# Expert loop: down projection evacuated in two halves with its semaphores recounted, and weight, output-row and small-vector loads reordered across the queues

A Trainium2 kernel in raw Bass, reviewed for correctness before it was run.

## The reference

~~~python
import math
import jax, jax.numpy as jnp
from jax import lax
import numpy as np
D_MODEL = 1024
BATCH = 1
SEQ = 1024
DEPTH = 1
DSA_HEADS = D_MODEL // 128
DSA_HEAD_DIM = 64
DSA_LATENT = D_MODEL // 8
IDX_HEADS = 4
IDX_DIM = 32
TOPK_MAX = 256
DIFF_HEADS = D_MODEL // 256
DIFF_QK_DIM = 64
DIFF_V_DIM = 2 * DIFF_QK_DIM
DSA_OUT = DSA_HEADS * DSA_HEAD_DIM
DIFF_OUT = DIFF_HEADS * DIFF_V_DIM
MIX_WIDTH = DSA_OUT + DIFF_OUT
IN_SPLITS = (DSA_HEADS * DSA_HEAD_DIM,
             DSA_LATENT,
             IDX_HEADS * IDX_DIM,
             IDX_DIM,
             IDX_HEADS,
             DIFF_HEADS * 2 * DIFF_QK_DIM,
             DIFF_HEADS * 2 * DIFF_QK_DIM,
             DIFF_HEADS * DIFF_V_DIM)
IN_WIDTH = sum(IN_SPLITS)
Q_BLOCK = 128
N_GROUPS = 4
EXPERTS_PER_GROUP = 8
N_EXPERTS = N_GROUPS * EXPERTS_PER_GROUP
EXPERT_TOPK = 2
D_EXPERT = D_MODEL // 4
EPS = 1e-6
kernel_name = "hybrid_dsa_diffattn_hmoe_block"
def rms_norm(x, g):
    xf = x.astype(jnp.float32)
    y = xf * lax.rsqrt(jnp.mean(xf * xf, axis=-1, keepdims=True) + EPS)
    return (y * g.astype(jnp.float32)).astype(x.dtype)
def alibi_slopes(n):
    return jnp.asarray([2.0 ** (-8.0 * (i + 1) / n) for i in range(n)], dtype=jnp.float32)
def lambda_init(layer):
    return 0.8 - 0.6 * math.exp(-0.3 * layer)
def to_blocks(a):
    b, s = a.shape[:2]
    a = a.reshape((b, s // Q_BLOCK, Q_BLOCK) + a.shape[2:])
    return jnp.moveaxis(a, 1, 0)
def from_blocks(a):
    a = jnp.moveaxis(a, 0, 1)
    return a.reshape((a.shape[0], -1) + a.shape[3:])
def dsa_attention(q, c_kv, q_idx, k_idx, w_idx, w_uk, w_uv, slopes):
    L = q.shape[1]
    n_blocks = L // Q_BLOCK
    topk = min(TOPK_MAX, L // 4)
    key_pos = jnp.arange(L)
    q_abs = jnp.einsum('bshd,hcd->bshc', q, w_uk)
    scale = DSA_HEAD_DIM ** -0.5
    idx_scale = IDX_DIM ** -0.5
    def block(args):
        blk, qa, qi, wi = args
        q_pos = blk * Q_BLOCK + jnp.arange(Q_BLOCK)
        causal = key_pos[None, :] <= q_pos[:, None]
        rel = jax.nn.relu(jnp.einsum('bqhd,bsd->bqhs', qi, k_idx) * idx_scale)
        score = jnp.einsum('bqhs,bqh->bqs', rel, wi)
        score = jnp.where(causal[None], score, -jnp.inf)
        _, sel = lax.top_k(score, topk)
        kv_sel = jax.vmap(lambda ck, i: ck[i])(c_kv, sel)
        s = jnp.einsum('bqhc,bqkc->bqhk', qa, kv_sel).astype(jnp.float32) * scale
        dist = (q_pos[None, :, None] - sel).astype(jnp.float32)
        s = s - slopes[None, None, :, None] * dist[:, :, None, :]
        s = jnp.where((dist >= 0)[:, :, None, :], s, -jnp.inf)
        p = jax.nn.softmax(s, axis=-1).astype(kv_sel.dtype)
        o_lat = jnp.einsum('bqhk,bqkc->bqhc', p, kv_sel)
        return jnp.einsum('bqhc,hcd->bqhd', o_lat, w_uv)
    out = lax.map(block, (jnp.arange(n_blocks), to_blocks(q_abs), to_blocks(q_idx), to_blocks(w_idx)))
    return from_blocks(out)
def diff_attention(q, k, v, lam, lam_init, sub_g, slopes):
    L = q.shape[1]
    n_blocks = L // Q_BLOCK
    key_pos = jnp.arange(L)
    scale = DIFF_QK_DIM ** -0.5
    def block(args):
        blk, qb = args
        q_pos = blk * Q_BLOCK + jnp.arange(Q_BLOCK)
        dist = (q_pos[:, None] - key_pos[None, :]).astype(jnp.float32)
        s = jnp.einsum('bqhmd,bshmd->bhmqs', qb, k).astype(jnp.float32) * scale
        s = s - slopes[None, :, None, None, None] * dist
        s = jnp.where(dist >= 0, s, -jnp.inf)
        p = jax.nn.softmax(s, axis=-1)
        a = p[:, :, 0] - lam * p[:, :, 1]
        return jnp.einsum('bhqs,bshe->bqhe', a.astype(v.dtype), v)
    o = from_blocks(lax.map(block, (jnp.arange(n_blocks), to_blocks(q))))
    return rms_norm(o, sub_g) * (1.0 - lam_init)
def hier_moe(h, w_group, b_group, w_router, b_router, w_gate, w_up, w_down):
    T = h.shape[0]
    g_logits = jnp.dot(h, w_group).astype(jnp.float32) + b_group.astype(jnp.float32)
    g_prob = jax.nn.softmax(g_logits, axis=-1)
    g_sel = jnp.argmax(g_logits, axis=-1)
    p_g = jnp.take_along_axis(g_prob, g_sel[:, None], axis=-1)
    e_logits = (jnp.dot(h, w_router).astype(jnp.float32) + b_router.astype(jnp.float32))
    e_logits = e_logits.reshape(T, N_GROUPS, EXPERTS_PER_GROUP)
    e_logits = jnp.take_along_axis(e_logits, g_sel[:, None, None], axis=1)[:, 0]
    top_v, top_i = lax.top_k(e_logits, EXPERT_TOPK)
    top_w = jax.nn.softmax(top_v, axis=-1) * p_g
    eid = g_sel[:, None] * EXPERTS_PER_GROUP + top_i
    gates = jnp.sum(jax.nn.one_hot(eid, N_EXPERTS, dtype=jnp.float32) * top_w[..., None], axis=1)
    gates = gates.astype(h.dtype)
    y = jnp.zeros_like(h)
    for e in range(N_EXPERTS):
        hid = jax.nn.silu(jnp.dot(h, w_gate[e])) * jnp.dot(h, w_up[e])
        y = y + gates[:, e:e + 1] * jnp.dot(hid, w_down[e])
    return y
def setup_inputs(seed: int = 0) -> dict:
    key = jax.random.key(seed)
    ks = jax.random.split(key, 26)
    f32 = jnp.float32
    D = D_MODEL
    def nrm(k, shape, std):
        return jax.random.normal(k, shape, f32) * std
    def gain(k, shape):
        return 1.0 + 0.05 * jax.random.normal(k, shape, f32)
    return {
        "x": nrm(ks[0], (BATCH, SEQ, D), 1.0),
        "c": nrm(ks[1], (BATCH, D), 1.0),
        "w_ada": nrm(ks[2], (DEPTH, D, 6 * D), 0.5 * D ** -0.5),
        "b_ada": nrm(ks[3], (DEPTH, 6 * D), 0.02),
        "g_attn": gain(ks[4], (DEPTH, D)),
        "w_in": nrm(ks[5], (DEPTH, D, IN_WIDTH), D ** -0.5),
        "g_kv": gain(ks[6], (DEPTH, DSA_LATENT)),
        "w_uk": nrm(ks[7], (DEPTH, DSA_HEADS, DSA_LATENT, DSA_HEAD_DIM), DSA_LATENT ** -0.5),
        "w_uv": nrm(ks[8], (DEPTH, DSA_HEADS, DSA_LATENT, DSA_HEAD_DIM), DSA_LATENT ** -0.5),
        "lam_q1": nrm(ks[9], (DEPTH, DIFF_QK_DIM), 0.1),
        "lam_k1": nrm(ks[10], (DEPTH, DIFF_QK_DIM), 0.1),
        "lam_q2": nrm(ks[11], (DEPTH, DIFF_QK_DIM), 0.1),
        "lam_k2": nrm(ks[12], (DEPTH, DIFF_QK_DIM), 0.1),
        "g_sub": gain(ks[13], (DEPTH, DIFF_V_DIM)),
        "w_out": nrm(ks[14], (DEPTH, MIX_WIDTH, D), MIX_WIDTH ** -0.5),
        "g_moe": gain(ks[15], (DEPTH, D)),
        "w_group": nrm(ks[16], (DEPTH, D, N_GROUPS), D ** -0.5),
        "b_group": nrm(ks[17], (DEPTH, N_GROUPS), 0.01),
        "w_router": nrm(ks[18], (DEPTH, D, N_EXPERTS), D ** -0.5),
        "b_router": nrm(ks[19], (DEPTH, N_EXPERTS), 0.01),
        "w_gate": nrm(ks[20], (DEPTH, N_EXPERTS, D, D_EXPERT), D ** -0.5),
        "w_up": nrm(ks[21], (DEPTH, N_EXPERTS, D, D_EXPERT), D ** -0.5),
        "w_down": nrm(ks[22], (DEPTH, N_EXPERTS, D_EXPERT, D), D_EXPERT ** -0.5),
        "g_final": gain(ks[23], (D,)),
    }
def reference(x, c, w_ada, b_ada, g_attn, w_in, g_kv, w_uk, w_uv, lam_q1, lam_k1, lam_q2, lam_k2,
              g_sub, w_out, g_moe, w_group, b_group, w_router, b_router, w_gate, w_up, w_down, g_final):
    B, S, D = x.shape
    dsa_slopes = alibi_slopes(DSA_HEADS)
    diff_slopes = alibi_slopes(DIFF_HEADS)
    split_pts = list(np.cumsum(IN_SPLITS)[:-1])
    c_act = jax.nn.silu(c)
    for l in range(DEPTH):
        mod = jnp.dot(c_act, w_ada[l]) + b_ada[l]
        shift_a, scale_a, gate_a, shift_m, scale_m, gate_m = jnp.split(mod, 6, axis=-1)
        h = rms_norm(x, g_attn[l]) * (1.0 + scale_a[:, None]) + shift_a[:, None]
        proj = jnp.dot(h, w_in[l])
        dq, dlat, iq, ik, iw, fq, fk, fv = jnp.split(proj, split_pts, axis=-1)
        dq = dq.reshape(B, S, DSA_HEADS, DSA_HEAD_DIM)
        dlat = rms_norm(dlat, g_kv[l])
        iq = iq.reshape(B, S, IDX_HEADS, IDX_DIM)
        iw = iw * (IDX_HEADS ** -0.5)
        fq = fq.reshape(B, S, DIFF_HEADS, 2, DIFF_QK_DIM)
        fk = fk.reshape(B, S, DIFF_HEADS, 2, DIFF_QK_DIM)
        fv = fv.reshape(B, S, DIFF_HEADS, DIFF_V_DIM)
        o_dsa = dsa_attention(dq, dlat, iq, ik, iw, w_uk[l], w_uv[l], dsa_slopes)
        lam0 = lambda_init(l)
        lam = (jnp.exp(jnp.sum(lam_q1[l].astype(jnp.float32) * lam_k1[l].astype(jnp.float32)))
               - jnp.exp(jnp.sum(lam_q2[l].astype(jnp.float32) * lam_k2[l].astype(jnp.float32)))
               + lam0)
        o_diff = diff_attention(fq, fk, fv, lam, lam0, g_sub[l], diff_slopes)
        o = jnp.concatenate([o_dsa.reshape(B, S, DSA_OUT), o_diff.reshape(B, S, DIFF_OUT)], axis=-1)
        x = x + gate_a[:, None] * jnp.dot(o, w_out[l])
        h = rms_norm(x, g_moe[l]) * (1.0 + scale_m[:, None]) + shift_m[:, None]
        y = hier_moe(h.reshape(B * S, D), w_group[l], b_group[l], w_router[l], b_router[l],
                     w_gate[l], w_up[l], w_down[l]).reshape(B, S, D)
        x = x + gate_m[:, None] * y
    return rms_norm(x, g_final)
_drawn_inputs = setup_inputs
def setup_inputs(seed=0):
    import zlib
    import numpy as np
    out = dict(_drawn_inputs(seed))
    spreads = {}
    factors = {'g_kv': 7.386,
     'lam_q1': 8.0,
     'lam_k1': 8.0,
     'lam_k2': 43.744,
     'g_sub': 5.134,
     'g_moe': 3.457,
     'b_group': 8.0,
     'b_router': 8.0,
     'lam_q2': 8.0}
    for name, (base, spread) in spreads.items():
        noise = np.random.default_rng([zlib.crc32(name.encode()), seed]).standard_normal(out[name].shape)
        drawn = base * np.exp(spread * noise) if base else spread * noise
        out[name] = __import__('jax').numpy.asarray(drawn.astype(out[name].dtype))
    for name, factor in factors.items():
        out[name] = (out[name] * factor).astype(out[name].dtype)
    return out
~~~

## The kernel before

This version passed the check below.

Parts that the change does not touch are left out, as marked.

~~~python
import math
from contextlib import ExitStack
import concourse.bass as bass
from concourse import mybir
F32 = mybir.dt.float32
I32 = mybir.dt.int32
U32 = mybir.dt.uint32
BF16 = mybir.dt.bfloat16
ALU = mybir.AluOpType
ACT = mybir.ActivationFunctionType
AX_X = mybir.AxisListType.X
P = 128
BANK = 512
def tile_at(i):
    return ("diff", "dsa")[i // 32], i % 4, 7 - i // 4 % 8
def groups_of(i):
    kind, _, t = tile_at(i)
    step = 4 if kind == "diff" else 2
    return [(b, min(b + step, t + 1)) for b in range(0, t + 1, step)]
def half_bank(p):
    return p if p < 8 else p % 4
def behind(p):
# ... lines 23 to 31 left out
THIRD = third_groups()
# ... lines 33 to 36 left out
def hybrid_layer(nc, x, c, w_ada, b_ada, g_attn, w_in, g_kv, w_uk, w_uv, lam_q1, lam_k1, lam_q2, lam_k2,
                 g_sub, w_out, g_moe, w_group, b_group, w_router, b_router, w_gate, w_up, w_down, g_final, out):
    _, S, D = x.shape
    T = S // P
    KC = D // P
    _, NH, LAT, DH = w_uk.shape
    DV = g_sub.shape[1]
    QD = lam_q1.shape[1]
    NG = w_group.shape[2]
    NE = w_router.shape[2]
    EPG = NE // NG
    NR = NG + NE
    DE = w_gate.shape[3]
    IH = 4
    ID = 32
    OFF_LAT = NH * DH
    OFF_FQ = OFF_LAT + LAT + IH * ID + ID + IH
    NIDX = OFF_FQ - OFF_LAT
    DIFF = (w_in.shape[2] - OFF_FQ) // 3
    NDIFF = DIFF // DV
    TOPK = min(256, S // 4)
    T0 = TOPK // P
    EPS = 1e-6
    LAM0 = 0.8 - 0.6 * math.exp(0.0)
    NEG = -1e30
    LOW = -3.0e38
    FIXED = 0
    CAPS = [10, 5, 4, 4, 4, 4] + [3] * 7 + [2] * 9 + [1] * 10
    SEQ = [25, 26, 5, 23, 3, 12, 31, 14, 29, 20, 0, 7, 9, 16, 17, 6, 27, 4, 28, 19, 21, 8, 13, 11, 18, 30, 1, 10, 2, 24, 22, 15]
    ROWS = 32
    RING = 6
    NOV = 30
    SPILLED = 6
    EARLY = 4
    IN_X = 2
    CHUNKS = [a for a in SEQ for _ in range(CAPS[a])]
    NSTEP = len(CHUNKS) // 4
    NT = NSTEP + NOV
    MODC = 2 * KC
    NROW = 6 * D // BANK - 4
    HALVES = 2 * (3 * DIFF + NH * DH) // P
    KV = NH + T
    SLABS = [8, 9, 12, 13] + list(range(8)) + [10, 11, 14, 15]
    KV_FROM = 10
    UNITS = 4
    NA = 2 * UNITS * T
    GROUPS = [0]
# ... lines 84 to 104 left out
    SCW = at
    NS = len(sel_tiles)
    ONACT = 2
    ONDVE = NS - ONACT
    h2_dram = nc.dram_tensor("h2_rows", [S, D], F32, kind="Internal").ap()
    mod_dram = nc.dram_tensor("modulation_row", [1, NROW * BANK], F32, kind="Internal").ap()
    x2_dram = nc.dram_tensor("residual_rows", [SPILLED * P, D], F32, kind="Internal").ap()
    y_dram = nc.dram_tensor("expert_rows", [2 * S, D], F32, kind="Internal").ap()
    ctx = ExitStack()
    with ctx:
        def sb(name, shape, dt=F32):
            return ctx.enter_context(nc.sbuf_tensor(name, shape, dt))
        def sem(name):
            return ctx.enter_context(nc.semaphore(name))
# ... lines 119 to 131 left out
        HT = sb("HT", [P, KC, S])
        QKV = sb("QKV", [P, 6 * 4096])
        X = sb("X", [P, 8192])
        SC = sb("SC", [P, SCW])
        BIAS = sb("BIAS", [P, 3, S])
        R = sb("R", [P, S])
# ... lines 138 to 189 left out
        PS = ctx.enter_context(nc.psum_tensor("PS", [P, 8, BANK], F32))
# ... lines 191 to 193 left out
        WI = QKV[:, 4 * 4096:4 * 4096 + KC * NIDX].rearrange("p (j n) -> p j n", j=KC)
# ... lines 195 to 197 left out
        WIK = QKV[:, 5 * 4096:5 * 4096 + KC * P].rearrange("p (j n) -> p j n", j=KC)
        WD = QKV[:, 5 * 4096 + 1024:5 * 4096 + 1024 + KC * (LAT + IH)].rearrange("p (j n) -> p j n", j=KC)
        XT = X[:, :].rearrange("p (t d) -> p t d", t=T)
# ... lines 201 to 203 left out
        RL = X[:, 3 * S:5 * S].rearrange("p (a n) -> p a n", a=2)
        WS = X[:, 5 * S:7 * S].rearrange("p (a j n) -> p a j n", a=2, j=KC)
# ... lines 206 to 209 left out
        HF = HT[:, :, :].rearrange("p k n -> p (k n)")
        sc_buf = [X[:, 2 * S * n:2 * S * (n + 1)].rearrange("p (m n) -> p m n", m=2) for n in range(4)]
        PT = [a.rearrange("p (g n) -> p g n", g=4) for a in (HF[:, 0:2048], QKV[:, 5 * 4096:5 * 4096 + 2048])]
# ... lines 213 to 278 left out
        oh_done, route_done = sem("oh_done"), sem("route_done")
        gu_in = [sem(f"gu_in{i}") for i in range(RING)]
        dn_in = [sem(f"dn_in{i}") for i in range(RING)]
        xg_in = [sem(f"xg_in{i}") for i in range(2)]
        y_out = [sem(f"y_out{i}") for i in range(2)]
        idx_done, t_ps, t_sb, gu_ps, sg_done, hid_done, ht_ps, ht_sb, dn_ps, y_sb, rows_out = (
            sem(n) for n in ("idx_done", "t_ps", "t_sb", "gu_ps", "sg_done", "hid_done", "ht_ps",
                             "ht_sb", "dn_ps", "y_sb", "rows_out"))
        yg_in = [sem(f"yg_in{i}") for i in range(T)]
        cb_done, fin_sq, fin_done, fin_out, diag_done, mix_ps = (
# ... lines 289 to 292 left out
        WGU = [w.rearrange("p (g c n) -> p c g n", g=2, c=KC) for w in gu_at]
        WDN = [w.rearrange("p (c n) -> p c n", c=2) for w in dn_at]
        xg = [HF[:, 1024 * i:1024 * (i + 1)] for i in range(2)]
        hgT = [HF[:, 2048 + 1024 * i:3072 + 1024 * i] for i in range(2)]
        ysb = [HF[:, 4096 + 1024 * i:5120 + 1024 * i] for i in range(2)]
        sg = [HF[:, 6144 + 256 * i:6400 + 256 * i] for i in range(2)]
        hh_done, x2_half = sem("hh_done"), sem("x2_half")
# ... lines 300 to 311 left out
        chosen, tally = (BIAS[:, 0, T * NE * i:T * NE * (i + 1)].rearrange("p (t e) -> p t e", t=T) for i in range(2))
        em, fell, gk = BIAS[:, 0, 512:512 + NE], BIAS[:, 0, 544:544 + NE], BIAS[:, 0, 576:576 + NG]
        past_row, slot_row = BIAS[:, 0, 640:768], BIAS[:, 0, 768:896]
        iota_last, iota_128, iota_1 = gkv[:, :], gsub[:, 0:NOV + 1], gsub[:, 64:64 + NOV]
        def by_slot(a, bits):
            return a.bitcast(BF16).rearrange("p (k t n) -> p k t n", k=2, n=bits)
# ... lines 318 to 332 left out
        def gate_up_load(sp, e, b):
            for dst, src in ((gu_at[b][:, 0:2048], wg_d), (gu_at[b][:, 2048:4096], wu_d)):
                sp.dma_start(dst, src[bass.ds(e, 1)].rearrange("o p n -> (o p) n")).then_inc(gu_in[b], 16)
        def down_load(sp, e, b):
            sp.dma_start(dn_at[b], wd_d[bass.ds(e, 1)].rearrange("o p n -> (o p) n")).then_inc(dn_in[b], 16)
        eid_done = sem("eid_done")
# ... lines 339 to 348 left out
        def _(sp):
            sp.dma_start(vrows[0:MODC, :], b_ada[0, 0:2 * D].rearrange("(j p) -> j p", p=P)).then_inc(vec_in, 16)
            for i, v in enumerate((c, g_attn)):
                sp.dma_start(vrows[MODC + KC * i:MODC + KC * (i + 1), :], v[0].rearrange("(j p) -> j p", p=P)
                             ).then_inc(vec_in, 16)
# ... lines 354 to 363 left out
                             ).then_inc(ada_in[i % 4], 16)
            def b_load(r):
                sp.dma_start(brow[:, r % 2, :], b_ada[:, BANK * (4 + r):BANK * (5 + r)]).then_inc(b_in[r % 2], 16)
            def slab_load(i):
                at = P * SLABS[i] + (OFF_FQ - NH * DH if SLABS[i] >= 4 else 0)
                if i >= 2:
                    sp.wait_ge(pj_ps, 2 * (i - 1))
                sp.dma_start(WS[:, i % 2], win_d[:, :, at:at + P]).then_inc(ws_in[i % 2], 16)
            for i in range(4):
                ada_pair(i)
                if i == 0:
                    sp.dma_start(WI, win_d[:, :, OFF_LAT:OFF_FQ]).then_inc(wi_in, 16)
            for r in range(2):
                b_load(r)
            for i in range(4):
                sp.wait_ge(part_ps, i + 1)
                ada_load(4 + i)
                if i == 1:
                    sp.wait_ge(xt_ps, 2 * KC)
                    for n in range(2):
                        slab_load(n)
            for r in range(NROW):
                if r + 4 < NROW:
                    sp.wait_ge(arow_ps, r + 1)
                    ada_load(8 + r)
# ... lines 389 to 395 left out
            for i in range(4, HALVES // 2):
                slab_load(i)
            sp.dma_start(wgr[:, :, 0:NG], w_group[0].rearrange("(j p) n -> p j n", p=P)).then_inc(wgr_in, 16)
            sp.dma_start(wgr[:, :, NG:NR], w_router[0].rearrange("(j p) n -> p j n", p=P)).then_inc(wgr_in, 16)
            sp.wait_ge(qk_done, NA)
            sp.dma_start(wo, w_out[0].rearrange("(k p) n -> p k n", p=P)).then_inc(wo_in, 16)
            for i in range(4):
                sp.wait_ge(row_out[i], 4 * NROW)
            for i, src in enumerate((mod_dram[0, D:2 * D], mod_dram[0, 2 * D:3 * D], g_moe[0])):
                sp.dma_start(mrows[KC * i:KC * (i + 1), :], src.rearrange("(j p) -> j p", p=P)).then_inc(mrow_in, 16)
                sp.dma_start(modc[:, i, :], src.rearrange("(p c) -> p c", c=KC)).then_inc(mrow_in, 16)
            sp.wait_ge(pv_done, GROUPS[NA // 2])
            sp.dma_start(gate_row, mod_dram[:, 0:D].partition_broadcast(P).rearrange("p o n -> p (o n)")
                         ).then_inc(vec_in, 16)
            sp.wait_ge(pv_done, GROUPS[NA])
            for t in range(T):
                sp.dma_start(XT[:, t, :], x_d[t]).then_inc(x_in[min(t, 1)], 16)
            def store_h2(t):
                sp.wait_ge(h2_done, t + 1)
                sp.dma_start(h2_dram[P * t:P * (t + 1), :], h2[:, t % 2, :]).then_inc(h2_out[t % 2], 16)
            def expert_of(w):
                sp.wait_ge(eid_done, 1)
                return sp.value_load(eid[0:1, SEQ[w]:SEQ[w] + 1], min_val=0, max_val=NE - 1)
            def freed(n):
                return [w for w in range(RING, NE) if last_use[w - RING] == n]
            for t in range(SPILLED):
                if t == EARLY + 1:
                    for w in range(IN_X):
                        gate_up_load(sp, expert_of(w), w)
                        down_load(sp, expert_of(w), w)
                sp.wait_ge(x2_half, 2 * t + 2)
                sp.dma_start(x2_dram[P * t:P * (t + 1), :], XT[:, t, :]).then_inc(x2_out, 16)
                store_h2(t)
            sp.wait_ge(x2_out, 16 * SPILLED)
            sp.wait_ge(h2T_ps, 2 * SPILLED)
            for w in range(IN_X, RING):
                if w == IN_X + 1:
                    sp.wait_ge(op_ps, 2 * T)
                elif w == IN_X + 2:
                    for t in range(SPILLED, T):
                        store_h2(t)
                elif w == RING - 1:
                    for i in range(2):
                        sp.wait_ge(h2_out[i], 16 * (T // 2))
                    sp.wait_ge(route_done, 1)
                    sp.dma_start(out_row, mod_dram[:, 3 * D:4 * D].partition_broadcast(P).rearrange("p o n -> p (o n)")
                                 ).then_inc(out_row_in, 16)
                    for i in range(2):
                        sp.wait_ge(xg_in[i], 16)
                gate_up_load(sp, expert_of(w), w)
                down_load(sp, expert_of(w), w)
            for n in range(NSTEP + 1):
                if n < NSTEP:
                    sp.wait_ge(gu_ps, n + 1)
                    for w in freed(n):
                        gate_up_load(sp, expert_of(w), w % RING)
                if n >= 1:
                    sp.wait_ge(dn_ps, n)
                    for w in freed(n - 1):
                        down_load(sp, expert_of(w), w % RING)
                    if n - 1 == last_use[max(range(IN_X, NE, RING))]:
                        for t in range(SPILLED):
                            sp.dma_start(XT[:, t, :], x2_dram[P * t:P * (t + 1), :]).then_inc(x2_back, 16)
            sp.wait_ge(route_done, 2)
            n_ov = sp.value_load(ovi[0:1, NOV:NOV + 1], min_val=0, max_val=NOV)
            def overflow_load(j, b):
                e = sp.value_load(ovi[0:1, bass.ds(j, 1)], min_val=0, max_val=NE - 1)
                gate_up_load(sp, e, b)
                down_load(sp, e, b)
            with sp.If(n_ov > 0):
                sp.wait_ge(ov_list, 2)
                for j in range(2):
                    with sp.If(n_ov > j):
                        overflow_load(j, j)
                with sp.Fori(0, NOV // 2) as i:
                    for b in range(2):
                        with sp.If(n_ov > 2 * i + b):
                            sp.wait_ge(y_sb, 2 * i + (NSTEP + b + 1))
                            settle(sp)
                            with sp.If(n_ov > 2 * i + (b + 2)):
                                overflow_load(2 * i + (b + 2), b)
            sp.wait_ge(rows_out, 1)
            for t in range(T):
                for k in range(2):
                    row = S * k + P * t
                    sp.dma_start(yg[t][k], y_dram[row:row + P, :]).then_inc(yg_in[t], 16)
            for t in range(T):
                sp.wait_ge(fin_done, t + 1)
                sp.dma_start(out[0, P * t:P * (t + 1), :], XT[:, t, :]).then_inc(fin_out, 16)
            sp.wait_ge(fin_out, 16 * T)
        @block.gpsimd
        def _(pool):
# ... lines 488 to 529 left out
            rstd(T, T, LAT).then_inc(rstd_done, 1)
            for i, t in enumerate(sel_tiles):
                pool.wait_ge(ix_acc, IH * (i + 1))
                diag = SC[:, sc_off[t] + P * t:sc_off[t] + P * (t + 1)]
                pool.affine_select(out=diag, in_=diag, compare_op=ALU.is_ge, fill=LOW, base=0,
                                   pattern=[[-1, P]], channel_multiplier=1).then_inc(ix_mask, 1)
            def o_scale(h):
# ... lines 537 to 545 left out
                pool.tensor_tensor(orstd[:, b, :], orstd[:, b, :], neghalf[:, 0:4], ALU.pow).then_inc(o_rstd, 1)
            for i, t in enumerate(sel_tiles):
                w = P * (t + 1)
                sc = SC[:, sc_off[t]:sc_off[t] + w]
# ... lines 550 to 554 left out
            for h in range(NA // 8):
                o_scale(h)
            for t in range(T):
                pool.wait_ge(x2_sq, t + 1)
                rstd(2 * T + t, 1, D).then_inc(rstd_done, 1)
            def gather(n):
                if n >= 2:
                    pool.wait_ge(t_ps, n - 1)
                pool.indirect_dma_start(out=xg[n % 2], out_offset=None, in_=h2_dram,
                                        in_offset=bass.IndirectOffsetOnAxis(ap=lst[:, n:n + 1].bitcast(U32), axis=0),
                                        bounds_check=S - 1, oob_is_err=False).then_inc(xg_in[n % 2], 16)
            def scatter(n):
                pool.wait_ge(y_sb, n + 1)
                pool.indirect_dma_start(out=y_dram, out_offset=bass.IndirectOffsetOnAxis(
                                            ap=dst_rows[:, n:n + 1].bitcast(U32), axis=0), in_=ysb[n % 2], in_offset=None,
                                        bounds_check=2 * S - 1, oob_is_err=False).then_inc(y_out[n % 2], 16)
            def overflow_rows(n, i, b):
                ob = over(b)
                pool.wait_ge(t_ps, n - 1)
                pool.tensor_copy(idx[:, b:b + 1], lst[:, bass.ds(n, 1)]).then_inc(idx_done, 1)
                pool.tensor_copy(idx[:, b + 2:b + 3], dst_rows[:, bass.ds(n, 1)]).then_inc(idx_done, 1)
                pool.wait_ge(idx_done, 4 * i + 2 * (b + 1))
                settle(pool)
                pool.indirect_dma_start(out=xg[ob], out_offset=None, in_=h2_dram,
                                        in_offset=bass.IndirectOffsetOnAxis(ap=idx[:, b:b + 1].bitcast(U32), axis=0),
                                        bounds_check=S - 1, oob_is_err=False).then_inc(xg_in[ob], 16)
                pool.wait_ge(y_sb, n + 1)
                settle(pool)
                pool.indirect_dma_start(out=y_dram, out_offset=bass.IndirectOffsetOnAxis(
                                            ap=idx[:, b + 2:b + 3].bitcast(U32), axis=0), in_=ysb[ob], in_offset=None,
                                        bounds_check=2 * S - 1, oob_is_err=False).then_inc(y_out[ob], 16)
                pool.wait_ge(y_out[ob], i * 16 + 16 * (uses(ob) + 1))
            pool.wait_ge(route_done, 1)
            for i in range(2):
                pool.wait_ge(h2_out[i], 16 * (T // 2))
            for n in range(4):
                gather(n)
            pool.wait_ge(route_done, 2)
            for n in range(NSTEP):
# ... lines 594 to 600 left out
                    for b in range(2):
                        with pool.If(n_ov > 2 * i + b):
                            overflow_rows(2 * i + (NSTEP + b), i, b)
                            settle(pool)
            for b in range(2):
                pool.wait_ge(y_out[b], 16 * uses(b))
            pool.sem_inc(rows_out, 1)
            for t in range(T):
                pool.wait_ge(fin_sq, t + 1)
                rstd(3 * T + t, 1, D).then_inc(rstd_done, 1)
        @block.scalar
        def _(act):
            act.dma_start(gkv[:, :], g_kv.partition_broadcast(P).rearrange("p o n -> p (o n)")).then_inc(small_in, 16)
            act.dma_start(gsub[:, :], g_sub.partition_broadcast(P).rearrange("p o n -> p (o n)")).then_inc(small_in, 16)
            for i, v in enumerate((lam_q1, lam_k1, lam_q2, lam_k2)):
                act.dma_start(lamv[:, i, :], v.partition_broadcast(P).rearrange("p o n -> p (o n)")
                              ).then_inc(small_in, 16)
            act.dma_start(bgr[:, 0:NG], b_group.partition_broadcast(P).rearrange("p o n -> p (o n)")
                          ).then_inc(small_in, 16)
            act.dma_start(bgr[:, NG:NR], b_router.partition_broadcast(P).rearrange("p o n -> p (o n)")
                          ).then_inc(small_in, 16)
            act.wait_ge(cols_sb, 1)
            act.activation(cexp[:, :], cols[:, MODC:MODC + KC], ACT.Exp, scale=-1.0).then_inc(cexp_done, 1)
            for t in range(T):
                act.wait_ge(x_in[t // 2], 16)
                if t:
                    act.wait_ge(sq_done, t)
                act.activation(BIAS[:, 2, :], XT[:, t, :], ACT.Square, accum_out=ss[:, t:t + 1]).then_inc(sq_done, 1)
            for g in range(2 * KC):
                half, j = g // KC, g % KC
                if g not in xt_on_dve:
                    act.wait_ge(xt_ps, g + 1)
                    act.activation(HT[:, j, BANK * half:BANK * (half + 1)], PS[:, g % 4, :], ACT.Copy).then_inc(xt_act, 1)
# ... lines 634 to 724 left out
            def square(h):
# ... lines 726 to 728 left out
                for k in range(4):
                    if h or k:
                        act.wait_ge(o_square, 4 * h + k)
                    act.activation(osq, PS[:, 6 + h % 2, P * k:P * (k + 1)], ACT.Square,
# ... lines 733 to 746 left out
            for i in range(NA):
                n = len(groups_of(i))
                for j in range(min(n, 2)):
                    if not on_dve(GROUPS[i] + j):
                        keep_turned(i, j)
                if 7 <= i < NA // 2 + 4 and i % 4 == 3:
# ... lines 753 to 755 left out
                for j in range(2, n):
                    if not on_dve(GROUPS[i] + j):
                        keep_turned(i, j)
                    if i + 3 < NA and j < 4:
# ... lines 760 to 787 left out
            def ev_t(e, b):
                act.wait_ge(t_ps, e + 1)
                if not isinstance(e, int) or e >= 2:
                    act.wait_ge(gu_ps, e - 1)
                for c_ in range(KC // 2):
                    at = slice(P * c_, P * (c_ + 1))
                    end = act.activation(hgT[b][:, at], PS[:, 0, at], ACT.Identity, bias=modc[:, 0, c_:c_ + 1],
                                         scale=gm[:, c_:c_ + 1])
                end.then_inc(t_sb, 1)
            def ev_sg(e, b):
                act.wait_ge(gu_ps, e + 1)
                if not isinstance(e, int) or e >= 2:
                    act.wait_ge(hid_done, e - 1)
                act.activation(sg[b], PS[:, 2 + b, 0:DE], ACT.Sigmoid).then_inc(sg_done, 1)
            def ev_h(e, b):
                act.wait_ge(ht_ps, e + 1)
                if not isinstance(e, int) or e >= 2:
                    act.wait_ge(dn_ps, e - 1)
                act.activation(hidT[b], PS[:, 4 + 3 * b, 0:DE], ACT.Copy).then_inc(ht_sb, 1)
            ev_t(0, 0)
            ev_sg(0, 0)
            ev_t(1, 1)
            for n in range(NSTEP):
                ev_h(n, n % 2)
                if n + 1 < NSTEP:
                    ev_sg(n + 1, (n + 1) % 2)
                if n + 2 < NSTEP:
                    ev_t(n + 2, n % 2)
            act.wait_ge(route_done, 2)
            n_ov = act.value_load(ovi[0:1, NOV:NOV + 1], min_val=0, max_val=NOV)
            with act.If(n_ov > 0):
                with act.Fori(0, NOV // 2) as i:
                    for b in range(2):
                        with act.If(n_ov > 2 * i + b):
# ... lines 822 to 824 left out
                            ev_h(n, over(b))
            act.dma_start(gfin, g_final.partition_broadcast(P)).then_inc(act_in, 16)
            for i, t in enumerate(mixed):
                for k in range(2):
                    act.activation(diag[:, i, k, :], ident[:, :], ACT.Copy, scale=rt[:, 5 + k, t:t + 1]
# ... lines 830 to 842 left out
        def _(dve):
# ... lines 844 to 883 left out
            for i in range(4):
# ... lines 885 to 888 left out
                if i == 0:
                    for g in xt_on_dve[2:]:
                        keep_x(g)
                a, b = slice(2 * i, 2 * i + 2), slice(KC + 2 * i, KC + 2 * i + 2)
                dve.wait_ge(ada_done, i + 1)
                dve.tensor_tensor(mod[:, a], PS[:, 7, 4 * i:4 * i + 2], cols[:, a], ALU.add).then_inc(mod_done, 1)
# ... lines 895 to 901 left out
                for j in (2 * i, 2 * i + 1):
                    if j not in aff_on_act:
                        dve.tensor_scalar(HT[:, j, :], HT[:, j, :], sc1[:, j:j + 1], mod[:, j:j + 1], ALU.mult, ALU.add
                                          ).then_inc(aff_dve, 1)
            dve.wait_ge(small_in, 16 * 8)
            for i in range(2):
                dve.tensor_tensor_reduce(lamv[:, 2 * i, :], lamv[:, 2 * i, :], lamv[:, 2 * i + 1, :], 1.0, 0.0,
                                         ALU.mult, ALU.add, lam2[:, i:i + 1]).then_inc(lam_ready, 1)
            link(dve.tensor_scalar(gsub[:, :], gsub[:, :], (1.0 - LAM0) * DV ** 0.5, None, ALU.mult))
            for r in range(NROW):
                dve.wait_ge(ada_in[r % 4], 16 * (r // 4 + 3))
# ... lines 913 to 920 left out
            for t in range(T):
                dve.scalar_tensor_tensor(out=ckv[:, LAT * t:LAT * (t + 1)], in0=ckv[:, LAT * t:LAT * (t + 1)],
                                         scalar=ss[:, T + t:T + t + 1], in1=gkv[:, :], op0=ALU.mult, op1=ALU.mult
                                         ).then_inc(ckv_done, 1)
            dve.wait_ge(lat_sb, 2 * T)
# ... lines 926 to 1087 left out
            dve.wait_ge(cols_ps, 3)
            dve.tensor_tensor(bgr[:, :], bgr[:, :], PS[:, 7, 0:NR], ALU.add).then_inc(wgr_ready, 1)
            dve.tensor_tensor(wgr[:, :, :], wgr[:, :, :], gcol[:, :].unsqueeze(2).to_broadcast([P, KC, NR]), ALU.mult
                              ).then_inc(wgr_ready, 1)
            v1, v2, e2, key, w1, w2, vg, pg = (rt[:, i, :] for i in (1, 2, 3, 4, 5, 6, 13, 0))
            def route(q):
# ... lines 1094 to 1098 left out
                dve.scalar_tensor_tensor(out=lg, in0=PS[:, 6, 0:NR], scalar=ss[:, 2 * T + q:2 * T + q + 1],
                                         in1=bgr[:, :], op0=ALU.mult, op1=ALU.add).then_inc(lg_sb, 1)
                dve.wait_ge(lg_sb, q + 1)
                link(dve.tensor_reduce(vg[:, one], gl, AX_X, ALU.max))
# ... lines 1103 to 1169 left out
            def order_experts():
# ... lines 1171 to 1181 left out
                dve.wait_ge(tables_set, 2 * NE)
                for i, (col, out_) in enumerate(((cap_col, junk), (base_col, key_e))):
                    dve.tensor_tensor_reduce(out_, is_at, tables[0:NE, i, :], 1.0, 0.0, ALU.mult, ALU.add, col
                                             ).then_inc(ranked, 1)
# ... lines 1186 to 1188 left out
            for t in range(T + 1):
                if t < T:
                    for h in range(2):
# ... lines 1192 to 1197 left out
                        n = 2 * t + h
                        part = slice(BANK * h, BANK * (h + 1))
                        dve.wait_ge(op_ps, n + 1)
                        if n >= 2:
                            dve.wait_ge(x2_half, n - 1)
                        dve.tensor_tensor(proj[:, h, :], PS[:, n % 4, :], gate_row[:, part], ALU.mult
                                          ).then_inc(op_sb, 1)
                        dve.wait_ge(op_sb, n + 1)
                        if n == 0:
                            dve.wait_ge(x_in[0], 16 + 16)
                        elif n == 2:
                            dve.wait_ge(x_in[1], 16 + 16 * (T - 1))
                        ins = dve.tensor_tensor(XT[:, t, part], proj[:, h, :], XT[:, t, part], ALU.add)
                        ins.then_inc(x2_half, 1)
                if t >= 1:
# ... lines 1213 to 1219 left out
            link.n += 1
            dve.tensor_tensor(gx[:, :, :], logits[:, :, 0:NG], vg.unsqueeze(2).to_broadcast([P, T, NG]), ALU.subtract
                              ).then_inc(e2_in, 1)
            dve.tensor_tensor(e2, v2, v1, ALU.subtract).then_inc(e2_in, 1)
# ... lines 1224 to 1264 left out
                chain(dve.tensor_copy(ovi[:, 0:NOV], ovx[:, 0:NOV]))
                dve.sem_inc(ov_list, 1)
            def ev_hid(e, b):
                dve.wait_ge(sg_done, e + 1)
                if not isinstance(e, int) or e >= 1:
                    dve.wait_ge(hid_done, e)
                if not isinstance(e, int) or e >= 2:
                    dve.wait_ge(ht_ps, e - 1)
                dve.tensor_tensor(hh, PS[:, 2 + b, 0:DE], sg[b], ALU.mult).then_inc(hh_done, 1)
                dve.wait_ge(hh_done, e + 1)
                dve.tensor_tensor(hid[b], hh, PS[:, 2 + b, DE:2 * DE], ALU.mult).then_inc(hid_done, 1)
            def ev_y(e, b, stored):
                dve.wait_ge(dn_ps, e + 1)
                dve.wait_ge(y_out[b], stored * 16)
                dve.tensor_tensor(ysb[b], PS[:, 5:7, :].rearrange("p a n -> p (a n)"), out_row, ALU.mult
                                  ).then_inc(y_sb, 1)
            def ev_t(e, b):
                dve.wait_ge(t_ps, e + 1)
                if not isinstance(e, int) or e >= 2:
                    dve.wait_ge(gu_ps, e - 1)
                for c_ in range(KC // 2, KC):
                    at = slice(P * (c_ - KC // 2), P * (c_ - KC // 2 + 1))
                    end = dve.tensor_scalar(hgT[b][:, P * c_:P * (c_ + 1)], PS[:, 1, at], gm[:, c_:c_ + 1],
                                            modc[:, 0, c_:c_ + 1], ALU.mult, ALU.add)
                end.then_inc(t_sb, 1)
            dve.wait_ge(modc_set, 1)
            dve.wait_ge(out_row_in, 16)
            ev_t(0, 0)
            weigh_experts()
            ev_hid(0, 0)
            ev_t(1, 1)
            for n in range(NSTEP):
                if n + 1 < NSTEP:
                    ev_hid(n + 1, (n + 1) % 2)
                if n + 2 < NSTEP:
                    ev_t(n + 2, n % 2)
                ev_y(n, n % 2, n // 2)
            dve.wait_ge(route_done, 2)
            n_ov = dve.value_load(ovi[0:1, NOV:NOV + 1], min_val=0, max_val=NOV)
            with dve.If(n_ov > 0):
                place_overflow()
                with dve.Fori(0, NOV // 2) as i:
# ... lines 1307 to 1341 left out
        def _(pe):
# ... lines 1343 to 1611 left out
            for t in range(T + 2):
                if t < T:
                    project_out(2 * t)
                if t == 0:
                    pe.wait_ge(cols_sb, 2)
                    pe.wait_ge(wgr_in, 32)
                    for j in range(KC):
                        end = pe.matmul(PS[:, 7, 0:NR], mcol[:, j:j + 1].to_broadcast([P, P]), wgr[:, j, :],
                                         start=(j == 0), stop=(j == KC - 1))
                    end.then_inc(cols_ps, 1)
# ... lines 1622 to 1643 left out
                if 1 <= t <= T:
# ... lines 1645 to 1649 left out
                    for j in range(KC):
                        end = pe.matmul(PS[:, 6, 0:NR], h2T[:, q % 2, P * j:P * (j + 1)],
                                         wgr[:, j, :], start=(j == 0), stop=(j == KC - 1))
                    end.then_inc(lg_ps, 1)
# ... lines 1654 to 1665 left out
            def turn_rows(e, b, arrived):
                pe.wait_ge(xg_in[b], arrived)
                if not isinstance(e, int) or e >= 1:
                    pe.wait_ge(t_sb, 2 * e)
                for c_ in range(KC):
# ... lines 1671 to 1673 left out
            def gate_up(e, b, parts, arrived):
                pe.wait_ge(t_sb, 2 * e + 2)
                for w, count in arrived:
                    pe.wait_ge(gu_in[w], 2 * count)
                if not isinstance(e, int) or e >= 2:
                    pe.wait_ge(hid_done, e - 1)
                for c_ in range(KC):
                    for w, g, size in parts:
                        at = slice(ROWS * g, ROWS * (g + size))
                        end = pe.matmul(PS[at, 2 + b, :], hgT[b][:, P * c_ + at.start:P * c_ + at.stop],
                                         WGU[w][:, c_, :, :], start=(c_ == 0), stop=(c_ == KC - 1))
                end.then_inc(gu_ps, 1)
            def turn_hidden(e, b):
                pe.wait_ge(hid_done, e + 1)
                if not isinstance(e, int) or e >= 2:
                    pe.wait_ge(ht_sb, e - 1)
                for c_ in range(2):
                    end = pe.transpose(PS[:, 4 + 3 * b, P * c_:P * (c_ + 1)],
                                        hid[b].rearrange("p (k c) -> p c k", c=2)[:, c_, :], ident[:, :])
                end.then_inc(ht_ps, 1)
            def down_proj(e, b, parts, arrived):
                pe.wait_ge(ht_sb, e + 1)
                for w, count in arrived:
                    pe.wait_ge(dn_in[w], count)
                if not isinstance(e, int) or e >= 1:
                    pe.wait_ge(y_sb, e)
                for h in range(2):
                    for c_ in range(2):
                        for w, g, size in parts:
                            at = slice(ROWS * g, ROWS * (g + size))
                            end = pe.matmul(PS[at, 5 + h, :], hidT[b][:, P * c_ + at.start:P * c_ + at.stop],
                                             WDN[w][:, c_, BANK * h:BANK * (h + 1)], start=(c_ == 0), stop=(c_ == 1))
                end.then_inc(dn_ps, 1)
            def weights_of(n):
                return ([(w % RING, g, size) for w, g, size in parts[n]],
                        sorted({(w % RING, 16 * (w // RING + 1)) for w, _, _ in parts[n]}))
            turn_rows(0, 0, 16)
            gate_up(0, 0, *weights_of(0))
            turn_rows(1, 1, 16)
            for n in range(NSTEP):
                turn_hidden(n, n % 2)
                if n + 1 < NSTEP:
                    gate_up(n + 1, (n + 1) % 2, *weights_of(n + 1))
                if n + 2 < NSTEP:
                    turn_rows(n + 2, n % 2, 16 * (n // 2 + 2))
# ... lines 1719 to 1721 left out
            with pe.If(n_ov > 0):
                pe.wait_ge(ov_rows, 4)
                list_tokens(3, 0, T, NOV, ov_row_is, ov_low, ov_high).then_inc(sel_ps, 1)
                with pe.Fori(0, NOV // 2) as i:
                    for b in range(2):
                        with pe.If(n_ov > 2 * i + b):
                            n = 2 * i + (NSTEP + b)
                            turn_rows(n, over(b), i * 16 + 16 * (uses(over(b)) + 1))
                            arrived = i * 16 + 16 * (len(range(b, NE, RING)) + 1)
                            gate_up(n, over(b), [(b, 0, 4)], [(b, arrived)])
                            turn_hidden(n, over(b))
# ... lines 1733 to 1738 left out
            pe.wait_ge(x2_back, 16 * SPILLED)
            for i, t in enumerate(mixed):
                if i == 2:
                    pe.wait_ge(rows_out, 1)
                add_into(i, ident[:, :], XT[:, t, :], True, False)
            pe.wait_ge(diag_done, 8)
            for i, t in enumerate(mixed):
                pe.wait_ge(yg_in[t], 32)
                add_into(i, diag[:, i, 0, :], yg[t][0], False, False)
                add_into(i, diag[:, i, 1, :], yg[t][1], False, True).then_inc(mix_ps, 1)
_INS = ["x", "c", "w_ada", "b_ada", "g_attn", "w_in", "g_kv", "w_uk", "w_uv", "lam_q1", "lam_k1", "lam_q2", "lam_k2",
        "g_sub", "w_out", "g_moe", "w_group", "b_group", "w_router", "b_router", "w_gate", "w_up", "w_down", "g_final"]
def kernel(**inputs):
    import numpy as _np
# ... lines 1753 to 1757 left out
    for name in _INS:
        a = _np.ascontiguousarray(inputs[name])
        arrays[f"in_{name}_dram"] = a
        args.append(nc.dram_tensor(f"in_{name}_dram", a.shape, _mybir.dt.from_np(a.dtype), kind="ExternalInput").ap())
    shape = inputs["x"].shape
    args.append(nc.dram_tensor("out_0_dram", shape, _mybir.dt.float32, kind="ExternalOutput").ap())
# ... lines 1764 to 1767 left out
~~~

## The change

The down projection of each expert step is signalled per 512-column half. The Vector engine can then scale bank 5 while the tensor engine still fills bank 6, and the next step can refill bank 5 early. Every wait on `dn_ps` and `y_sb` is restated for two increments per step. The eight small vector loads move from the Activation queue to SP. The `out_row` load and slot 4's down weights are issued after the first two gathers, and the Vector engine waits for `out_row` only after `weigh_experts()`.

~~~diff
--- before.py
+++ after.py
@@ -372,8 +372,17 @@
             for i in range(4):
                 ada_pair(i)
                 if i == 0:
                     sp.dma_start(WI, win_d[:, :, OFF_LAT:OFF_FQ]).then_inc(wi_in, 16)
+            sp.dma_start(gkv[:, :], g_kv.partition_broadcast(P).rearrange("p o n -> p (o n)")).then_inc(small_in, 16)
+            sp.dma_start(gsub[:, :], g_sub.partition_broadcast(P).rearrange("p o n -> p (o n)")).then_inc(small_in, 16)
+            for i, v in enumerate((lam_q1, lam_k1, lam_q2, lam_k2)):
+                sp.dma_start(lamv[:, i, :], v.partition_broadcast(P).rearrange("p o n -> p (o n)")
+                             ).then_inc(small_in, 16)
+            sp.dma_start(bgr[:, 0:NG], b_group.partition_broadcast(P).rearrange("p o n -> p (o n)")
+                         ).then_inc(small_in, 16)
+            sp.dma_start(bgr[:, NG:NR], b_router.partition_broadcast(P).rearrange("p o n -> p (o n)")
+                         ).then_inc(small_in, 16)
             for r in range(2):
                 b_load(r)
             for i in range(4):
                 sp.wait_ge(part_ps, i + 1)
@@ -437,21 +446,23 @@
                 elif w == RING - 1:
                     for i in range(2):
                         sp.wait_ge(h2_out[i], 16 * (T // 2))
                     sp.wait_ge(route_done, 1)
+                    for i in range(2):
+                        sp.wait_ge(xg_in[i], 16)
                     sp.dma_start(out_row, mod_dram[:, 3 * D:4 * D].partition_broadcast(P).rearrange("p o n -> p (o n)")
                                  ).then_inc(out_row_in, 16)
-                    for i in range(2):
-                        sp.wait_ge(xg_in[i], 16)
+                    down_load(sp, expert_of(w - 1), w - 1)
                 gate_up_load(sp, expert_of(w), w)
-                down_load(sp, expert_of(w), w)
+                if w != RING - 2:
+                    down_load(sp, expert_of(w), w)
             for n in range(NSTEP + 1):
                 if n < NSTEP:
                     sp.wait_ge(gu_ps, n + 1)
                     for w in freed(n):
                         gate_up_load(sp, expert_of(w), w % RING)
                 if n >= 1:
-                    sp.wait_ge(dn_ps, n)
+                    sp.wait_ge(dn_ps, 2 * n)
                     for w in freed(n - 1):
                         down_load(sp, expert_of(w), w % RING)
                     if n - 1 == last_use[max(range(IN_X, NE, RING))]:
                         for t in range(SPILLED):
@@ -469,9 +480,9 @@
                         overflow_load(j, j)
                 with sp.Fori(0, NOV // 2) as i:
                     for b in range(2):
                         with sp.If(n_ov > 2 * i + b):
-                            sp.wait_ge(y_sb, 2 * i + (NSTEP + b + 1))
+                            sp.wait_ge(y_sb, 4 * i + 2 * (NSTEP + b + 1))
                             settle(sp)
                             with sp.If(n_ov > 2 * i + (b + 2)):
                                 overflow_load(2 * i + (b + 2), b)
             sp.wait_ge(rows_out, 1)
@@ -563,9 +574,9 @@
                 pool.indirect_dma_start(out=xg[n % 2], out_offset=None, in_=h2_dram,
                                         in_offset=bass.IndirectOffsetOnAxis(ap=lst[:, n:n + 1].bitcast(U32), axis=0),
                                         bounds_check=S - 1, oob_is_err=False).then_inc(xg_in[n % 2], 16)
             def scatter(n):
-                pool.wait_ge(y_sb, n + 1)
+                pool.wait_ge(y_sb, 2 * n + 2)
                 pool.indirect_dma_start(out=y_dram, out_offset=bass.IndirectOffsetOnAxis(
                                             ap=dst_rows[:, n:n + 1].bitcast(U32), axis=0), in_=ysb[n % 2], in_offset=None,
                                         bounds_check=2 * S - 1, oob_is_err=False).then_inc(y_out[n % 2], 16)
             def overflow_rows(n, i, b):
@@ -577,9 +588,9 @@
                 settle(pool)
                 pool.indirect_dma_start(out=xg[ob], out_offset=None, in_=h2_dram,
                                         in_offset=bass.IndirectOffsetOnAxis(ap=idx[:, b:b + 1].bitcast(U32), axis=0),
                                         bounds_check=S - 1, oob_is_err=False).then_inc(xg_in[ob], 16)
-                pool.wait_ge(y_sb, n + 1)
+                pool.wait_ge(y_sb, 4 * i + 2 * (NSTEP + b + 1))
                 settle(pool)
                 pool.indirect_dma_start(out=y_dram, out_offset=bass.IndirectOffsetOnAxis(
                                             ap=idx[:, b + 2:b + 3].bitcast(U32), axis=0), in_=ysb[ob], in_offset=None,
                                         bounds_check=2 * S - 1, oob_is_err=False).then_inc(y_out[ob], 16)
@@ -609,17 +620,8 @@
                 pool.wait_ge(fin_sq, t + 1)
                 rstd(3 * T + t, 1, D).then_inc(rstd_done, 1)
         @block.scalar
         def _(act):
-            act.dma_start(gkv[:, :], g_kv.partition_broadcast(P).rearrange("p o n -> p (o n)")).then_inc(small_in, 16)
-            act.dma_start(gsub[:, :], g_sub.partition_broadcast(P).rearrange("p o n -> p (o n)")).then_inc(small_in, 16)
-            for i, v in enumerate((lam_q1, lam_k1, lam_q2, lam_k2)):
-                act.dma_start(lamv[:, i, :], v.partition_broadcast(P).rearrange("p o n -> p (o n)")
-                              ).then_inc(small_in, 16)
-            act.dma_start(bgr[:, 0:NG], b_group.partition_broadcast(P).rearrange("p o n -> p (o n)")
-                          ).then_inc(small_in, 16)
-            act.dma_start(bgr[:, NG:NR], b_router.partition_broadcast(P).rearrange("p o n -> p (o n)")
-                          ).then_inc(small_in, 16)
             act.wait_ge(cols_sb, 1)
             act.activation(cexp[:, :], cols[:, MODC:MODC + KC], ACT.Exp, scale=-1.0).then_inc(cexp_done, 1)
             for t in range(T):
                 act.wait_ge(x_in[t // 2], 16)
@@ -801,9 +803,9 @@
                 act.activation(sg[b], PS[:, 2 + b, 0:DE], ACT.Sigmoid).then_inc(sg_done, 1)
             def ev_h(e, b):
                 act.wait_ge(ht_ps, e + 1)
                 if not isinstance(e, int) or e >= 2:
-                    act.wait_ge(dn_ps, e - 1)
+                    act.wait_ge(dn_ps, 2 * e - 2)
                 act.activation(hidT[b], PS[:, 4 + 3 * b, 0:DE], ACT.Copy).then_inc(ht_sb, 1)
             ev_t(0, 0)
             ev_sg(0, 0)
             ev_t(1, 1)
@@ -1273,12 +1275,13 @@
                 dve.tensor_tensor(hh, PS[:, 2 + b, 0:DE], sg[b], ALU.mult).then_inc(hh_done, 1)
                 dve.wait_ge(hh_done, e + 1)
                 dve.tensor_tensor(hid[b], hh, PS[:, 2 + b, DE:2 * DE], ALU.mult).then_inc(hid_done, 1)
             def ev_y(e, b, stored):
-                dve.wait_ge(dn_ps, e + 1)
                 dve.wait_ge(y_out[b], stored * 16)
-                dve.tensor_tensor(ysb[b], PS[:, 5:7, :].rearrange("p a n -> p (a n)"), out_row, ALU.mult
-                                  ).then_inc(y_sb, 1)
+                for h in range(2):
+                    part = slice(BANK * h, BANK * (h + 1))
+                    dve.wait_ge(dn_ps, 2 * e + h + 1)
+                    dve.tensor_tensor(ysb[b][:, part], PS[:, 5 + h, :], out_row[:, part], ALU.mult).then_inc(y_sb, 1)
             def ev_t(e, b):
                 dve.wait_ge(t_ps, e + 1)
                 if not isinstance(e, int) or e >= 2:
                     dve.wait_ge(gu_ps, e - 1)
@@ -1287,11 +1290,11 @@
                     end = dve.tensor_scalar(hgT[b][:, P * c_:P * (c_ + 1)], PS[:, 1, at], gm[:, c_:c_ + 1],
                                             modc[:, 0, c_:c_ + 1], ALU.mult, ALU.add)
                 end.then_inc(t_sb, 1)
             dve.wait_ge(modc_set, 1)
-            dve.wait_ge(out_row_in, 16)
             ev_t(0, 0)
             weigh_experts()
+            dve.wait_ge(out_row_in, 16)
             ev_hid(0, 0)
             ev_t(1, 1)
             for n in range(NSTEP):
                 if n + 1 < NSTEP:
@@ -1694,17 +1697,17 @@
             def down_proj(e, b, parts, arrived):
                 pe.wait_ge(ht_sb, e + 1)
                 for w, count in arrived:
                     pe.wait_ge(dn_in[w], count)
-                if not isinstance(e, int) or e >= 1:
-                    pe.wait_ge(y_sb, e)
                 for h in range(2):
+                    if not isinstance(e, int) or e >= 1:
+                        pe.wait_ge(y_sb, 2 * e + h - 1)
                     for c_ in range(2):
                         for w, g, size in parts:
                             at = slice(ROWS * g, ROWS * (g + size))
                             end = pe.matmul(PS[at, 5 + h, :], hidT[b][:, P * c_ + at.start:P * c_ + at.stop],
                                              WDN[w][:, c_, BANK * h:BANK * (h + 1)], start=(c_ == 0), stop=(c_ == 1))
-                end.then_inc(dn_ps, 1)
+                    end.then_inc(dn_ps, 1)
             def weights_of(n):
                 return ([(w % RING, g, size) for w, g, size in parts[n]],
                         sorted({(w % RING, 16 * (w // RING + 1)) for w, _, _ in parts[n]}))
             turn_rows(0, 0, 16)
~~~

## The check

The check is the build for the chip, then a run in the instruction-level simulator with its race detector on. The run must end, and the outputs must be finite and agree with the reference within bounds. The ways it can end:

A. it passes
B. a data race: two accesses to the same memory (SBUF, PSUM or DRAM) that nothing orders, a PSUM bank conflict among them
C. a semaphore race: a wait that different increments can meet, or an increment or clear that is not ordered with a wait and can change what the wait sees
D. deadlock or hang: instructions wait on each other for ever, whether the build finds the cycle, the simulator stops, or the run times out
E. NaN or inf turns up in an output or on the way
F. wrong values: finite, but they differ from the reference by more than the check allows
G. a read of memory that was never written or still holds another tile's data, or an access out of bounds
H. the build refuses the kernel: no space, an operand or instruction that the hardware rules do not allow, or a check of the builder such as low-precision accumulation
I. the chip stops the program with an error

## The review, before the run

**Recount of `dn_ps` and `y_sb` (highest risk).** Each step e now adds two to both. `CAPS` sums to 80, so `NSTEP` is 20. The static loop ends at 40, and all `NOV` overflow steps would bring it to 100.

- `ev_y`: `dve.wait_ge(dn_ps, 2 * e + h + 1)`. Step 0 waits for 1 and 2, step 19 for 39 and 40. `end.then_inc(dn_ps, 1)` is now inside the `h` loop, after the last matmul of that half. Correct.
- `down_proj`: `pe.wait_ge(y_sb, 2 * e + h - 1)`. For e=1, h=0 this is 1, so step 0's bank 5 has been read. For h=1 it is 2, so bank 6 has been read. Step 0 skips the wait as before.
- `ev_h`: `2 * e - 2` is 2 at e=2. Both halves of step 0 have finished with `hidT[0]` before it is overwritten.
- SP ring: `sp.wait_ge(dn_ps, 2 * n)` covers steps 0..n-1 before `freed(n - 1)` reloads and before the `x2_back` loads.
- `scatter`: `2 * n + 2` requires both halves of `ysb`.
- Overflow on SP and Pool: with n = 2i+NSTEP+b, 2(n+1) = 4i+2(NSTEP+b+1), exactly as written. Register forms such as `2 * e` and `e - 1` were already used in `turn_rows` and other waits.

Each of these semaphores has a single, in-order incrementing engine, so no wait can be met by a wrong increment.

**PSUM banks.** DVE reads bank 5 of step e while PE writes bank 6 of step e. These are different banks, which the Trainium skill's PSUM page allows. PE returns to bank 5 only after that half's `y_sb`. Banks 4 and 7 (hidden transposes), 0 and 1 (row transposes) and 2 and 3 (gate/up) keep their old guards. Matmul order and start/stop flags are unchanged, so accumulation groups are unchanged.

**`ysb` reuse.** `dve.wait_ge(y_out[b], stored * 16)` still precedes both half writes. The slices of `ysb[b]`, `PS[:, 5 + h, :]` and `out_row` are all [128, 512].

**Later `out_row_in` wait.** The old wait also ordered `ev_t(0, 0)` and `weigh_experts()` behind SP's waits, so lost transitive ordering is the doubt.

- `h2_out` is still covered. Pool waits for both before gathering, the gather raises `xg_in`, PE waits for that, and `ev_t` waits for `t_ps`.
- `x2_out` guards the spilled rows of X. Ring slot 2 needs 4096+2048 = 6144 columns, the size of the six spilled rows, and SP loads it right after the `x2_out` wait. Scratch of `weigh_experts` there would already have collided.
- `out_row` itself cannot share memory with what `weigh_experts` touches, because before the change it had already landed when that ran.
- The first use of `out_row` is in `ev_y(0)`, after the moved wait.

**Deadlock from the later loads.** SP now needs both `xg_in` at 16 before `out_row` and slot 4's down weights. Gathers 0 and 1 need only `route_done` and `h2_out`, with no `t_ps` wait. Neither depends on `out_row` or on `dn_in[4]`. PE first needs slot 4's down weights in step 1, so it can only be late.

Slot 4 is loaded exactly once: `if w != RING - 2` skips it at w=4, and the w=5 pass issues `down_load(sp, expert_of(w - 1), w - 1)`. Its `dn_in` count of 16 is unchanged. `xg_in[0]` cannot reach 16 with the help of an early gather 2, because gather 2 waits for `t_ps`.

**Small loads on SP.** Two, four and two DMAs still give 128 for `dve.wait_ge(small_in, 16 * 8)`. They are issued before the visible `part_ps` waits, so SP does not block on their consumers.

**Numerics.** The same products and sums are formed. Only the evacuation is split.

**Least trust:** the moved `dve.wait_ge(out_row_in, 16)`, since the body of `weigh_experts` is not shown. Next is any unshown wait on `y_sb` or `dn_ps`. Some of the left-out spans around the loops are short and fit calls to the helpers already checked.

A 87%, B 5%, C 2%, D 3%, E 0.5%, F 1%, G 0.5%, H 1%, I 0%.

Forecast: A

## The result

The version passed the check. It also gave the right result on a Trainium2 chip.

## Which parts matter

Each of these was run through the same check:

- the change without its part at lines 376 to 446 (from `for r in range(2):`) of the kernel before: deadlocked ("DeadlockException: Deadlock detected! / simulate(): machine quiescent with 58 timeline(s) still parked — deadlock: /   core 0 I-10826: parked on DeviceAcquire { device: Engine { engine: DVE, component: WAIT_STAGE }, role: OTHER, parts: DeviceParts { mask: 65535, mode: 0 } }")
- the change without its part at lines 613 to 805 (from `act.dma_start(gkv[:, :], g_kv.partition_broadcast(P).rearrange("p o n `) of the kernel before: failed with a data race ("RaceCondition: Single-core race (core 0) / WRITE(gkv) without proper synchronization with prior op WRITE(gkv) that updates small_in to 16, but this WRITE only waited on small_in >= 0. Both are SDMA packets (numbered per (queue, engine) ring, over the whole run, in the order their producers registered them): prior is packets on HWDGE queue of Activation (qActDynamicHW) engines 0,1,2,3,4,5,6,7,8,9,10,11,12,13,14,15 (#0 on engine 0); current is packets on HWDGE queue of SP (qSPDynamicHW) engines 0,1,2,3,4,5,6,7,8,9,10,11,12,13,14,15 (#16 on engine 0): diffe")

## Why

**Evidence.** The whole change passed and gave the right result on the chip. The two runs with a part left out bear mainly on the move of the small loads. No run isolates the recount of `dn_ps` and `y_sb`, so that part of the explanation rests on the code.

**Small loads.** `dve.wait_ge(small_in, 16 * 8)` needs 128. SP now issues two, four and two loads of 16 each, which is exactly 128.
- Without lines 376 to 446, neither SP nor Activation issues these loads. Nothing printed can then raise `small_in`, and the run deadlocked. The message shows one of 58 parked timelines, instruction I-10826, parked on acquiring the Vector engine's wait stage, and names no semaphore. That it is this wait is inferred. In the printed code the increments are simply missing.
- Without lines 613 to 805, both queues issue the loads. The detector reported the second write of `gkv`, on SP's queue, as unordered with the first, on Activation's. Removal and insertion must go together.

The first part also holds the reordering of `out_row` and of slot 4's down load, which its run does not isolate. The second part also holds the new wait in `ev_h`. The reported fault was the one on `gkv`, so the second run says nothing about that wait.

**PSUM banks 5 and 6.** After step e-1 has read bank 5, `y_sb` is 2(e-1)+1 = 2e-1. After bank 6 it is 2e. `pe.wait_ge(y_sb, 2 * e + h - 1)` asks for exactly these values before refilling each bank. The old wait for `e` would let step 2 refill bank 5 at `y_sb` = 2, which step 0 alone supplies (not run). In the other direction, `dve.wait_ge(dn_ps, 2 * e + h + 1)` pairs each read with the increment now inside the `h` loop.

**`ysb`.** Scatter n waits for `2 * n + 2`, both halves of step n. With the old `n + 1`, scatter 0 could start after one half. Scatter 1 could start at 2, before `ysb[1]` had been written at all (not run). The reverse hazard keeps its guard: `dve.wait_ge(y_out[b], stored * 16)` stands before both half writes, and there is still one scatter per step.

**Weights and `hidT`.** `sp.wait_ge(dn_ps, 2 * n)` makes the down-weight reload follow both halves of step n-1. At the old `n`, the trip with n = 1 could pass after one half of step 0 (not run). `ev_h` waits for `2 * e - 2`, which is 2 at e=2, so both halves of step 0 have finished with `hidT[0]`.

**`out_row` and slot 4.** SP waits for both `xg_in` at 16 before issuing `out_row`. Gathers 0 and 1 come earlier on Pool and need `route_done` and `h2_out`, neither of which needs `out_row`, so no cycle forms. The moved `dve.wait_ge(out_row_in, 16)` still precedes the first printed use of `out_row`, in `ev_y(0, ...)`. The guard `if w != RING - 2` and the call `down_load(sp, expert_of(w - 1), w - 1)` give slot 4 one down load in the first fill of the ring. Dropping the guard alone would load it twice (not run).

**Overflow.** With n = 2i + NSTEP + b, the needed count 2(n + 1) equals the written `4 * i + 2 * (NSTEP + b + 1)` on SP and Pool.

**Not settled.** No output shows whether `n_ov` was above zero, so the overflow recount may not have executed. The body of `weigh_experts`, which is not printed, is covered only by the whole version passing. Which of the recounted waits are individually indispensable was not tested.

## On a chip

By the Trainium skill's PSUM page, two engines on one bank and 32-partition quadrant at once raise an error on hardware, and actual timing decides whether a missing order shows. This version also gave the right result on a Trainium2 chip, and the code keeps the concurrent access to banks 5 and 6 apart. Nothing shown says how often the chip run was repeated or whether it entered the overflow loop.

## The review in hindsight

The forecast was right. The deciding step was the count of every visible wait against two increments per step, including "2(n+1) = 4i+2(NSTEP+b+1), exactly as written" and the two separate thresholds in `down_proj`. The step "Two, four and two DMAs still give 128" named the balance that the two part-runs later upset: with the loads on neither queue the run deadlocked, and with them on both it raced on `gkv`.

One argument was weaker than it read. Ring slot 2 was placed in X because "6144 columns" equals the size of the six spilled rows. A firmer line is the `x2_back` load, which waits for `last_use[max(range(IN_X, NE, RING))]`, the last use of slot 2, before refilling `XT`. The conclusion does not change. Naming the body of `weigh_experts` as the place of least trust was fair, since it is not printed.

## What to carry to other kernels

When one increment per step becomes two, write the semaphore's value after each half of step e and check every waiter on every engine against it, including loop forms with a register index. When loads move to another queue, check removal and insertion as a pair: here the loads on neither queue deadlocked, and the loads on both raced. A part-run that stops at an early fault says nothing about the later edits in the same part.
